# A change to a kernel

A Trainium2 kernel in Tile. Each change is traced through the code before it is run; then its result is given, and at the end why.

## The inputs

From the reference program:

~~~python
D_MODEL = 1024
BATCH = 1
SEQ = 128
DEPTH = 2
DEC_BATCH = 1
DEC_SEQ = 512
PAST_LEN = 128
GRID_W = 64
MIX_WIDTH = D_MODEL
GROUP_W = MIX_WIDTH // 4
A_HEAD_DIM = 64
A_Q_HEADS = GROUP_W // A_HEAD_DIM
A_KV_HEADS = A_Q_HEADS // 2
B_HEADS = 4
B_V_DIM = GROUP_W // B_HEADS
B_QK_DIM = B_V_DIM // 2
POOL_WINDOWS = (2, 4, 8, 16)
C_GROUPS = len(POOL_WINDOWS)
C_GROUP_DIM = GROUP_W // C_GROUPS
CHUNK = 128
D_GROUPS = 4
D_GROUP_DIM = GROUP_W // D_GROUPS
D_FF = -(-8 * D_MODEL // (3 * 256)) * 256
N_MOD = 6
QBLOCK = 128
RMS_EPS = 1e-6
ROPE_THETA = 10000.0
IN_SIZES = [A_Q_HEADS * A_HEAD_DIM, A_KV_HEADS * A_HEAD_DIM, A_KV_HEADS * A_HEAD_DIM,
            B_HEADS * 2 * B_QK_DIM, B_HEADS * 2 * B_QK_DIM, B_HEADS * B_V_DIM,
            GROUP_W, 2 * GROUP_W]
IN_WIDTH = sum(IN_SIZES)
IN_SPLITS = [int(v) for v in np.cumsum(IN_SIZES)[:-1]]
kernel_name = "hybrid_diffusion_prefix_step"
~~~

The reference program's inputs, by name, type and shape:

~~~text
x_prompt: float32 [1, 128, 1024]
x_sample: float32 [1, 512, 1024]
cache_a_k: float32 [1, 2, 128, 2, 64]
cache_a_v: float32 [1, 2, 128, 2, 64]
cache_b_k: float32 [1, 2, 128, 4, 2, 32]
cache_b_v: float32 [1, 2, 128, 4, 64]
c: float32 [1, 1024]
c_ctx: float32 [1024]
w_mod: float32 [2, 1024, 6144]
b_mod: float32 [2, 6144]
g_pre_mix: float32 [2, 1024]
g_post_mix: float32 [2, 1024]
g_pre_ffn: float32 [2, 1024]
g_post_ffn: float32 [2, 1024]
w_in: float32 [2, 1024, 2048]
w_out: float32 [2, 1024, 1024]
a_q_norm: float32 [2, 64]
a_k_norm: float32 [2, 64]
b_lq1: float32 [2, 32]
b_lk1: float32 [2, 32]
b_lq2: float32 [2, 32]
b_lk2: float32 [2, 32]
b_subln: float32 [2, 64]
c_w: float32 [2, 4, 64, 64]
c_scale: float32 [2, 256]
d_v_norm: float32 [2, 256]
d_ws: float32 [2, 4, 128, 128]
d_bs: float32 [2, 4, 128]
w_gate: float32 [2, 1024, 2816]
w_up: float32 [2, 1024, 2816]
w_down: float32 [2, 2816, 1024]
~~~

## The kernel

This version passes the check below. Parts that the changes do not touch are left out, as marked.

~~~python
import math
from contextlib import ExitStack, contextmanager
import concourse.bass as bass
import concourse.tile as tile
from concourse import mybir
from concourse.masks import make_identity
F32 = mybir.dt.float32
F32R = mybir.dt.float32r
AF = mybir.ActivationFunctionType
ALU = mybir.AluOpType
AX = mybir.AxisListType
PSUM = bass.MemoryType.PSUM
D = 1024
NT = 5
TOK = NT * 128
KT = D // 128
DEPTH = 2
DFF = 2816
NF = DFF // 128
HALVES = [(0, 256), (256, 384)]
GROUPS = [list(range(0, 8)), list(range(8, 16)), list(range(16, 22))]
EPS = 1e-6
NP = 7
HP = 0
LAG = 2
PACE = 2
OH = 1
TX = 2
QX = (0, 2)
LC = 2
FIRST = ('s2', 'go', 'pt', 's2')
XRE = (0, 1)
PSA = 0
EARLY = (0, 0)
GV = (0, 1, 2, 3, 4)
WO2 = lambda s: [s.V, s.G]
SEQ = 'C B001 B101 B201 B301 B023 B123 B223 B323 B04 B14 B24 B34 A G001234 G101234 T0 T1 F T234'
GX = ''
PTE = (0, 0, 0)
NS = 8
NHL = 6
MB = 2
AE = (0, 0, 0, 0, 0, 0)
AF2 = (1, 1, 1, 1, 1, 1)
MODE = ((4, 3), (2, 5))
ESTEP = ((0, 0, 0, 0, 0), (1, 2, 2, 2, 1), (2, 2, 2, 2, 2))
GAP0 = 9
GAP = 2
PSV = 1
MODV = lambda i, k: k % 2
PTT = (3, 4)
TGO = 3
CG = (1,)
SB = 1.0 / math.sqrt(32.0)
EN = {'rb': 'VGV', 'ra': 'VGV', 'ra2': 'VGV', 'ksb': 'V', 'sqb': 'V', 'sqa': 'V', 'ksa': 'V', 'kca': 'G', 'w0': 'VG', 'w1': 'VVGV', 'w2': 'VVG', 'w3': 'VG', 'wo': 'GV', 'wd': 'V', 'wg': 'GV', 'pn': 'VG', 'pnf': 'VG', 'pvb': 'V', 'pva': 'G', 'ek': 'V', 'eq': 'S', 'eqa': 'V', 'eka': 'V', 'cx': 'V', 'dz': 'G', 'oc': 'S', 'pf': 'G', 'gm': 'GG', 'pm': 'V', 'w2h': 'G'}
class Kernel:
    def e(self, k, i=0):
        return getattr(self, EN[k][i])
    def es(self, k):
        return [getattr(self, x) for x in EN[k]]
    def copy(self, k, out, src):
        if EN[k] == "S":
            self.S.activation(out, src, AF.Copy)
        else:
            self.e(k).tensor_copy(out, src)
    def __init__(self, tc, es, a):
        self.tc, self.nc, self.a = tc, tc.nc, a
        nc = tc.nc
        self.V, self.G, self.S, self.T, self.SY = nc.vector, nc.gpsimd, nc.scalar, nc.tensor, nc.sync
        self.cp = es.enter_context(tc.tile_pool(name="cp", bufs=1))
        self.wp = es.enter_context(tc.tile_pool(name="wp", bufs=1))
        self.st = es.enter_context(tc.tile_pool(name="st", bufs=4))
        self.pa = es.enter_context(tc.tile_pool(name="pa", bufs=1))
        self.pp = es.enter_context(tc.tile_pool(name="pp", bufs=1, space=PSUM))
        self.n = 0
        self.rot = 0
    def nm(self, s):
        self.n += 1
        return f"{s}_{self.n}"
    def tl(self, pool, shape, tag, bufs=None, dt=F32):
        kw = {} if bufs is None else {"bufs": bufs}
        return pool.tile(shape, dt, tag=tag, name=self.nm(tag), **kw)
    STAT = {"ss": 4, "rs": 6, "ss6": 2, "rs6": 2, "ss8": 2, "rs8": 2, "ss2": 5, "nm": 4, "sm": 4, "rv": 4,
            "rb": 3, "d2": 1}
    def stat(self, n, tag):
        return self.tl(self.st, [128, n], tag, self.STAT[tag])
    PS = {"s2": 2, "pt": 2, "o": 1, "g": 1}
    def p(self, tag):
        return self.tl(self.pp, [128, 2, 512] if tag == "s2" else [128, 512], tag, self.PS[tag])
    def pg(self):
        self.rot ^= 1
        return self.p("go"[self.rot])
    def pair(self, tag):
        if tag == "s2":
            p = self.p(tag)
            return [p[:, 0], p[:, 1]]
        return [self.p(t) for t in (("g", "o") if tag == "go" else (tag, tag))]
    def sub_lo(self, eng, lo, src, hi):
        eng.tensor_tensor(lo, src, hi.bitcast(F32), op=ALU.subtract)
    def split(self, hi, lo, src, eng=None, hi_eng=None):
        if hi_eng is None or hi_eng is self.S:
            self.S.activation(hi, src, AF.Copy)
        else:
            hi_eng.tensor_scalar(hi, src, 1.0, None, op0=ALU.mult)
        self.sub_lo(eng or self.V, lo, src, hi)
    def rstd(self, out, ss, n, eps=EPS, more=None):
        if more is None:
            self.V.tensor_scalar(out, ss, n * eps, None, op0=ALU.add)
        else:
            self.V.tensor_scalar(out, ss, more, n * eps, op0=ALU.add, op1=ALU.add)
        self.G.tensor_tensor(out, out, self.mhalf[:, :out.shape[-1]], op=ALU.pow)
    def rstd2(self, ss):
        r = self.stat(1, "rs")
        self.rstd(r, ss[:, 0:1], D, more=ss[:, 1:2])
        return r
    def mark(self, engines):
        traced, out = self.nc.cur_bb.bb.instructions, []
        for e in engines:
            out.append(next(i for i in reversed(traced) if i.engine == e.engine))
        return out
    @contextmanager
    def behind(self, mark):
        with ExitStack() as es:
            for i in mark:
                es.enter_context(self.tc.issue_after(i))
            yield
    def step(self, gen, n, mark):
        with self.behind(mark):
            for _ in range(n):
                if next(gen, self) is self:
                    return False
        return True
    def chunk(self, src, engs, hi_eng=None):
        raw = self.tl(self.wp, [128, 1024], "raw", 3)
        self.SY.dma_start(raw, src)
        out = []
        for j in range(2):
            h = self.tl(self.wp, [128, 512], "wh", 8, F32R)
            l = self.tl(self.wp, [128, 512], "wl", 8, F32R)
            self.split(h, l, raw[:, j * 512:(j + 1) * 512], engs[j % len(engs)], hi_eng)
            out.append((h, l))
        return out
    def unit(self, srcs, engs, hi_eng=None):
        return [w for s in srcs for w in self.chunk(s, engs, hi_eng)]
    def mm3(self, out, a, b, first, last):
        ah, al = a
        bh, bl = b
        self.T.matmul(out, ah, bh, start=first, stop=False)
        self.T.matmul(out, ah, bl, start=False, stop=False)
        self.T.matmul(out, al, bh, start=False, stop=last)
    def hT(self, k, lo, n):
        if k >= KT:
            return self.AT[:, 0, k - KT, lo:lo + n], self.AT[:, 1, k - KT, lo:lo + n]
        return self.hTh[:, k, lo:lo + n], self.hTl[:, k, lo:lo + n]
    def gemm_tile(self, out, t, w, ks):
        for i, k in enumerate(ks):
            self.mm3(out, self.hT(k, t * 128, 128), w[i], i == 0, i == len(ks) - 1)
    def consts(self):
        nc, cp, V, G, SY, a = self.nc, self.cp, self.V, self.G, self.SY, self.a
        t = lambda shape, tag, dt=F32: self.tl(cp, shape, tag, 1, dt)
        self.c2 = t([128, 2 * KT + 30], "c2")
        V.memset(self.c2, 0.0)
        cc = self.c2[:, 0:2 * KT]
        SY.dma_start(cc, a["c2"])
        th = self.tl(self.wp, [128, 2 * KT], "raw", 3)
        self.S.activation(th, cc, AF.Tanh, scale=0.5)
        V.scalar_tensor_tensor(cc, th, 1.0, cc, op0=ALU.add, op1=ALU.mult)
        V.tensor_scalar(cc, cc, 0.5, None, op0=ALU.mult)
        self.identr = t([128, 128], "identr", F32R)
        id0 = self.tl(self.wp, [128, 1024], "raw", 3)[:, 0:128]
        make_identity(nc, id0)
        V.tensor_copy(self.identr, id0)
        self.ident = self.identr.bitcast(F32)
        self.fold = t([128, 64], "fold")
        V.tensor_tensor(self.fold, self.ident[:, 0:64], self.ident[:, 64:128], op=ALU.add)
        self.mhalf = t([128, 20], "mhalf")
        G.memset(self.mhalf, -0.5)
        self.hTh = t([128, KT, TOK], "hTh", F32R)
        self.hTl = t([128, KT, TOK], "hTl", F32R)
        self.ropeB = t([128, 2, NT, 32], "ropeB")
        self.invcnt = t([128, NT, 4], "invcnt")
        self.gA = t([128, 4, NT, 64], "gA")
        self.mc = t([128, DEPTH, 4, KT, 2], "mc")
        bg = self.tl(self.wp, [128, 1024], "raw", 3)[:, 0:128]
        SY.dma_start(bg, a["mod_bg"])
        p = self.p("pt")[:, 0:128]
        self.T.transpose(p, bg, self.ident)
        self.bgc = t([128, 128], "bgc")
        self.S.activation(self.bgc, p, AF.Copy)
        V.tensor_scalar(self.bgc[:, 96:128], self.bgc[:, 96:128], math.sqrt(D), None, op0=ALU.mult)
    def late_consts(self):
        self.SY.dma_start(self.ropeB, self.a["ropeB"])
        self.SY.dma_start(self.invcnt, self.a["invcnt"])
    COLS = {0: 0, 1: 1, 3: 2, 4: 3}
    def mod_finish(self, l, pair, w, base, p, al, bank):
        V, SY, T, a = self.V, self.SY, self.T, self.a
        nb = w // 128
        p = p[:, 0:w]
        cols = [v for v in range(2) if pair[v] in self.COLS]
        if cols:
            b = al("b")[:, 0:w]
            self.S.activation(b, p, AF.Copy)
            q = bank()[:, 0:w]
            for k in range(nb):
                T.transpose(q[:, k * 128:(k + 1) * 128], b[:, k * 128:(k + 1) * 128], self.ident)
            q = q.rearrange("p (k v h r) -> p v h k r", v=2, h=2, r=32)
        for v in cols:
            i, k0 = pair[v], base // 128
            m = self.mc[:, l, self.COLS[i], k0:k0 + 2 * nb, :].rearrange("p (h k) c -> p h k c", h=2)
            col = lambda j: self.bgc[:, j + k0:j + k0 + 2 * nb].rearrange("p (h k) -> p h k", h=2).unsqueeze(3) \
                .to_broadcast([128, 2, nb, 2])
            V.tensor_tensor(m, q[:, v, :, :, 0:2], col(48 * l + 8 * i), op=ALU.add)
            if i % 3 == 1:
                V.scalar_tensor_tensor(m, m, 1.0, col(96 + 16 * (i // 3) + 8 * l), op0=ALU.add, op1=ALU.mult)
        if len(cols) == 2:
            return
        bias, g = al("b")[:, 0:w], al("b")[:, 0:w]
        part = [(v, h, slice(64 * v + 32 * h, 64 * v + 32 * h + 32), base + h * w)
                for v in range(2) if v not in cols for h in range(2)]
        for v, h, r, c in part:
            i = pair[v]
            SY.dma_start(bias[r], a["b_mod"][l:l + 1, i * D + c:i * D + c + w].to_broadcast([32, w]))
            SY.dma_start(g[r], a[{2: "g_post_mix", 5: "g_post_ffn"}[i]][l:l + 1, c:c + w].to_broadcast([32, w]))
        r = slice(part[0][2].start, part[-1][2].stop)
        V.tensor_tensor(bias[r], p[r], bias[r], op=ALU.add)
        V.scalar_tensor_tensor(bias[r], bias[r], math.sqrt(D), g[r], op0=ALU.mult, op1=ALU.mult)
        for v, h, r, c in part:
            SY.dma_start(a["mrow"][l, pair[v], :, c:c + w], bias[r.start:r.start + 2])
    def mod(self, l, pair, al, p, bank, part=0, parts=1):
        n = D // parts
        w = n // 2
        src = self.a["w_mod"][l].rearrange("(k p) (i n) -> p k i n", p=128, n=D)[:, :, :, part * n:(part + 1) * n]
        for k0 in range(0, KT, 2):
            if parts == 1:
                raw = [None, None]
            else:
                x = al("raw").rearrange("p (k v n) -> p k v n", k=2, v=2)
                raw = [[x[:, k, v] for v in range(2)] for k in range(2)]
                for k in range(2):
                    self.SY.dma_start(x[:, k], src[:, k0 + k, pair[0]:pair[0] + 2])
            for k in range(2):
                if parts == 1:
                    raw[k] = [al("raw") for _ in range(2)]
                    for v in range(2):
                        self.SY.dma_start(raw[k][v], src[:, k0 + k, pair[v]])
                for j in range(4):
                    c = 2 * (k0 + k)
                    self.T.matmul(p[32 * j:32 * j + 32, 0:w], self.c2[:, c:c + 32],
                                  raw[k][j // 2][:, j % 2 * w:(j % 2 + 1) * w], start=c == 0, stop=c == 2 * KT - 2)
                if parts == 1:
                    yield
            if parts > 1:
                yield
        self.mod_finish(l, pair, w, part * n, p, al, bank)
        yield
    def s(self):
        return self.tl(self.pa, [128, 512], "s", NS)
    def ring(self, slots):
        n = -1
        while True:
            n += 1
            x = slots[n % len(slots)]
            yield x() if callable(x) else x
    def raw_slot(self, tag, bufs):
        return lambda: self.tl(self.pa, [128, 1024], tag, bufs)
    def mod_alloc(self, raw):
        def al(what, dt=F32):
            return next(raw) if what == "raw" else self.tl(self.pa, [128, 512], "s", NS, dt)
        return al
    def row(self, l, i, c, tile_):
        self.SY.dma_start(tile_, self.a["mrow"][l, i, c:c + 1, :].to_broadcast([128, D]))
        return tile_
    def prestat(self, xt, sq, junk):
        ss = self.stat(2, "ss")
        x = xt[:, 512:1024]
        self.S.activation(sq, xt[:, 0:512], AF.Square, accum_out=ss[:, 0:1])
        if PSA:
            self.S.activation(junk, x, AF.Square, accum_out=ss[:, 1:2])
        else:
            self.V.scalar_tensor_tensor(junk, x, 1.0, x, op0=ALU.mult, op1=ALU.mult, accum_out=ss[:, 1:2])
        return self.rstd2(ss)
    def pre_t(self, xt, r, i, xr, p):
        if XRE[i]:
            self.S.activation(xr, xt[:, i * 512:(i + 1) * 512], AF.Copy, scale=r)
        else:
            self.V.tensor_scalar(xr, xt[:, i * 512:(i + 1) * 512], r, None, op0=ALU.mult)
        p = p.rearrange("p (k n) -> p k n", n=128)
        for k in range(4):
            self.T.transpose(p[:, k, :], xr[:, k * 128:(k + 1) * 128], self.ident)
        return p
    def modulate(self, l, j, t, i, p, ht, eng):
        c = t // 4
        ht = ht.rearrange("p (k n) -> p k n", n=128)
        for k in range(4):
            m = lambda v: self.mc[:, l, v, 4 * i + k, c:c + 1]
            if MODV(i, k):
                self.S.activation(ht[:, k, :], p[:, k, :], AF.Identity, scale=m(j + 1), bias=m(j))
            else:
                self.V.tensor_scalar(ht[:, k, :], p[:, k, :], m(j + 1), m(j), op0=ALU.mult, op1=ALU.add)
        sl = slice(t * 128, (t + 1) * 128)
        self.split(self.hTh[:, 4 * i:4 * i + 4, sl], self.hTl[:, 4 * i:4 * i + 4, sl], ht, eng)
    def prenorm(self, l, j, t, xt, sq, work, tag, engs):
        r = self.prestat(xt, sq, work[1])
        p = self.pair(tag)
        for i in range(2):
            self.modulate(l, j, t, i, self.pre_t(xt, r, i, work[i], p[i]), work[i], engs[i])
    def postnorm(self, m, ss, grow, xt, dst, mul, cut=False):
        mul[0].tensor_tensor(m[0], m[0], grow[:, 0:512], op=ALU.mult)
        r = self.rstd2(ss)
        mul[1].tensor_tensor(m[1], m[1], grow[:, 512:1024], op=ALU.mult)
        for i in range(2):
            sl = slice(i * 512, (i + 1) * 512)
            self.V.scalar_tensor_tensor(xt[:, sl], m[i], r, xt[:, sl], op0=ALU.mult, op1=ALU.add)
            if cut:
                self.SY.dma_start(dst[:, sl], xt[:, sl])
        if not cut:
            self.SY.dma_start(dst, xt)
    def ytile(self, p, nq=0):
        y = self.ptile()[:, 0:512]
        if nq:
            self.S.activation(y[:, 0:nq], p[:, 0:nq], AF.Copy, scale=SB)
        self.S.activation(y[:, nq:], p[:, nq:], AF.Copy)
        return y
    def rope(self, out, src, cos, sin, ns, hd, tmp, e1, e2, e3):
        q = hd // 4
        s3 = src.rearrange("p (s d) -> p s d", d=hd)
        o3 = out.rearrange("p (s d) -> p s d", d=hd)
        sv = src.rearrange("p (s h two e) -> p s h two e", h=2, two=2, e=q)
        tv = tmp.rearrange("p (s h two e) -> p s h two e", h=2, two=2, e=q)
        sn = sin.rearrange("p (h two e) -> p h two e", h=2, two=2)
        for j in range(2):
            e1.tensor_tensor(tv[:, :, :, j, :], sv[:, :, :, 1 - j, :],
                             sn[:, :, j, :].unsqueeze(1).to_broadcast([128, ns, 2, q]), op=ALU.mult)
        e2.tensor_tensor(o3, s3, cos.unsqueeze(1).to_broadcast([128, ns, hd]), op=ALU.mult)
        e3.tensor_tensor(out, out, tmp, op=ALU.add)
    def k_stack_b(self, k3):
        stk = self.stk()
        sv = stk.rearrange("p s (a b e) -> p s a b e", a=2, e=32)
        kb = k3.unsqueeze(2).to_broadcast([128, 4, 2, 32])
        self.S.activation(sv[:, :, :, 0, :], kb, AF.Copy)
        self.sub_lo(self.e("ksb"), sv[:, :, :, 1, :], kb, sv[:, :, :, 0, :])
        return stk
    def trans_r(self, stk, p):
        p = p.rearrange("p (b c) -> p b c", c=128)
        for i in range(4):
            self.T.transpose(p[:, i, :].bitcast(F32R), stk[:, i, :], self.identr)
        return p
    def stk(self):
        return self.tl(self.pa, [128, 4, 128], "s", NS, F32R)
    def prep_b(self, l, t, y):
        S, V, G = self.S, self.V, self.G
        m1 = self.tl(self.pa, [128, 512], "s", NS)
        m2 = self.tl(self.pa, [128, 512], "s", NS)
        self.rope(m1, y, self.ropeB[:, 0, t], self.ropeB[:, 1, t], 16, 32, m2, *self.es("rb"))
        if t == 4:
            self.SY.dma_start(self.a["new_b_k"][0, l].rearrange("s h j e -> s (h j e)"), m1[:, 256:512])
        for j in range(2):
            pk, pq = self.pair("s2")
            sk = self.k_stack_b(m1[:, 256 + 128 * j:384 + 128 * j].rearrange("p (s e) -> p s e", e=32))
            p = self.trans_r(sk, pk)
# ... lines 361 to 364 left out
            sv = sq.rearrange("p s (a e) -> p s a e", e=32)
            S.activation(sv[:, :, 0:2, :], q3, AF.Copy)
            self.sub_lo(self.e("sqb"), sv[:, :, 2:4, :], q3, sv[:, :, 0:2, :])
            p = self.trans_r(sq, pq)
            self.copy("eq", self.sets[("B", j)][0][:, :, t * 128:(t + 1) * 128], p)
    def cache_b(self, l):
        c = self.tl(self.pa, [128, 512], "s", NS)
        self.SY.dma_start(c[:, 0:256], self.a["cache_b_k"][0, l].rearrange("s h j e -> s (h j e)"))
        self.SY.dma_start(c[:, 256:512], self.a["cache_b_v"][0, l].rearrange("s h e -> s (h e)"))
        for j in range(2):
            sk = self.k_stack_b(c[:, 128 * j:128 * j + 128].rearrange("p (s e) -> p s e", e=32))
            p = self.trans_r(sk, self.p("pt"))
            self.sets[("B", j)] = ((self.hTh, self.hTl)[j][:, 0:4],
                                   self.tl(self.pa, [128, 4, TOK + 128], "kt", 2, F32R))
            self.S.activation(self.sets[("B", j)][1][:, :, 0:128], p, AF.Copy)
        self.put_v(self.VB, 0, c[:, 256:512], self.G)
    def put_v(self, vt, s, y, eng):
        y = y.rearrange("p (h e) -> p h e", e=64)
        if eng is self.S:
            eng.activation(vt[:, s], y, AF.Copy)
        else:
            eng.tensor_copy(vt[:, s], y)
    def k_stack_a(self, sk, k, eng):
        sv = sk.rearrange("p (g s) (a e) -> p g s a e", s=2, e=64)
        kb = k.rearrange("p (g e) -> p g e", e=64).unsqueeze(2).to_broadcast([128, 2, 2, 64])
        self.S.activation(sv[:, :, 0], kb, AF.Copy)
        self.sub_lo(eng, sv[:, :, 1], kb, sv[:, :, 0])
    def cache_a(self, l):
        c = self.tl(self.pa, [128, 512], "s", NS)
        self.SY.dma_start(c[:, 0:128], self.a["cache_a_k"][0, l].rearrange("s h e -> s (h e)"))
        self.SY.dma_start(c[:, 128:256], self.a["cache_a_v"][0, l].rearrange("s h e -> s (h e)"))
        sk = self.stk()
        self.k_stack_a(sk, c[:, 0:128], self.e("kca"))
        self.put_v(self.VA, 0, c[:, 128:256], self.G)
        self.sets["A"] = (self.tl(self.pa, [128, 4, TOK], "qa", 1, F32R),
                          self.tl(self.pa, [128, 4, TOK + 128], "ka", 1, F32R))
        self.S.activation(self.sets["A"][1][:, :, 0:128], self.trans_r(sk, self.p("pt")), AF.Copy)
    def prep_a(self, l, t, y):
        S, V, G = self.S, self.V, self.G
# ... lines 404 to 412 left out
        V.tensor_tensor(x3, x3, rs.unsqueeze(2).to_broadcast([128, 6, 64]), op=ALU.mult)
# ... lines 414 to 425 left out
        qt, kt = self.sets["A"]
# ... lines 427 to 431 left out
    def att1(self, key, t, rv):
        T, V, S = self.T, self.V, self.S
# ... lines 434 to 439 left out
        P = [self.ptile(), self.ptile()]
# ... lines 441 to 480 left out
        return P[:1]
    def ptile(self):
        return self.tl(self.pa, [128, 640], "P", NP)
    def att2(self, key, ts, pos, rv):
        T, S = self.T, self.S
# ... lines 486 to 489 left out
        PT = self.tl(self.pa, [128, 5, 256], "PT", 4)
# ... lines 491 to 517 left out
    def subln(self, ts):
        n = len(ts) * 4
        m = self.mixB[:, ts[0]:ts[-1] + 1].rearrange("p t (h e) -> p (t h) e", e=64)
        sq = self.ptile()[:, 0:n * 64].rearrange("p (n e) -> p n e", e=64)
        self.S.activation(sq, m, AF.Square)
        ss = self.stat(8, "ss8")[:, :n]
        self.V.tensor_reduce(ss, sq, axis=AX.X, op=ALU.add)
        rs = self.stat(8, "rs8")[:, :n]
        self.rstd(rs, ss, 64)
        self.e("gm").tensor_tensor(m, m, rs.unsqueeze(2).to_broadcast([128, n, 64]), op=ALU.mult)
        self.e("gm", 1).tensor_tensor(m, m, self.gsub.unsqueeze(1).to_broadcast([128, n, 64]), op=ALU.mult)
    def pool_a(self, t):
        T, V, S = self.T, self.V, self.S
# ... lines 531 to 556 left out
    def pool_b(self, t, ph, pl):
        o = self.p("pt")
        for pr in range(2):
            c = slice(pr * 128, (pr + 1) * 128)
            self.mm3(o[:, c], (ph[:, pr, :], pl[:, pr, :]), (self.wch[:, c], self.wcl[:, c]), True, True)
        self.V.tensor_tensor(self.mixC[:, t].rearrange("p (g e) -> p g e", e=64),
                             o[:, 0:256].rearrange("p (g e) -> p g e", e=64),
                             self.invcnt[:, t].unsqueeze(2).to_broadcast([128, 4, 64]), op=ALU.mult)
        self.e("pm").tensor_tensor(self.mixC[:, t], self.mixC[:, t], self.cscale, op=ALU.mult)
    def prep_d(self, t, p):
        S, V, G = self.S, self.V, self.G
        y = self.tl(self.pa, [128, 512], "s", NS)
        S.activation(y, p, AF.Square)
        V.tensor_scalar(y, y, 0.044715, 1.0, op0=ALU.mult, op1=ALU.add)
        V.tensor_tensor(y, y, p, op=ALU.mult)
        S.activation(y, y, AF.Tanh, scale=math.sqrt(2.0 / math.pi))
# ... lines 573 to 579 left out
        V.scalar_tensor_tensor(v, v, r, self.gv, op0=ALU.mult, op1=ALU.mult)
        self.split(self.vh[:, t], self.vl[:, t], v, self.e("dz"))
    def gating(self):
        T, V = self.T, self.V
        for g in range(4):
            c = slice(g * 64, (g + 1) * 64)
            w = slice(g * 128, (g + 1) * 128)
            p = self.p("pt")
            o = p[:, 0:320].rearrange("p (t c) -> p t c", c=64)
            self.mm3(o, (self.ws[:, 0, w], self.ws[:, 1, w]), (self.vh[:, :, c], self.vl[:, :, c]), True, True)
            V.scalar_tensor_tensor(self.u[:, :, c], o, self.bs[:, g:g + 1], self.u[:, :, c],
                                   op0=ALU.add, op1=ALU.mult)
    def mix_t(self, parts, ts, k0):
        n = len(ts)
        p = self.p("g")[:, 0:len(parts) * n * 128].rearrange("p (k c) -> p k c", k=len(parts))
        for k, (mix, c) in enumerate(parts):
            for i, t in enumerate(ts):
                self.T.transpose(p[:, k, i * 128:(i + 1) * 128], mix[:, t, c:c + 128], self.ident)
        sl = slice(ts[0] * 128, (ts[-1] + 1) * 128)
        k1 = k0 + len(parts)
        if k0 >= KT:
            self.split(self.AT[:, 0, :, sl], self.AT[:, 1, :, sl], p)
        else:
            self.split(self.hTh[:, k0:k1, sl], self.hTl[:, k0:k1, sl], p)
    def mixer_smalls(self, l):
        SY, V, S, G, a, cp = self.SY, self.V, self.S, self.G, self.a, self.cp
# ... lines 606 to 615 left out
        V.tensor_reduce(d2, pr, axis=AX.X, op=ALU.add)
# ... lines 617 to 635 left out
        V.tensor_scalar(self.gv, self.gv, 16.0, None, op0=ALU.mult)
        self.bs = t([128, 4], "bs")
        SY.dma_start(self.bs, a["bs_t"][l])
        V.tensor_scalar(self.bs, self.bs, 0.5, None, op0=ALU.mult)
    def pool_consts(self, l):
        t = self.tl(self.pa, [128, 1280], "qa", 1, F32R)
        raw = self.tl(self.wp, [128, 1024], "raw", 3)
        self.SY.dma_start(raw[:, 0:640], self.a["band"])
        self.SY.dma_start(raw[:, 640:896], self.a["wc"][l])
        self.S.activation(t[:, 0:640], raw[:, 0:640], AF.Copy)
        self.split(t[:, 640:896], t[:, 896:1152], raw[:, 640:896], self.G)
        self.band = t[:, 0:512]
        self.edge = t[:, 512:640].rearrange("p (k g n) -> p k g n", k=4, g=4)
        self.wch, self.wcl = t[:, 640:896], t[:, 896:1152]
    def gate_consts(self, l):
        self.ws = self.tl(self.pa, [128, 2, 512], "t5", 3, F32R)
        raw = self.tl(self.wp, [128, 1024], "raw", 3)
        self.SY.dma_start(raw[:, 0:512], self.a["ws_t"][l])
        self.S.activation(self.ws[:, 0], raw[:, 0:512], AF.Copy, scale=0.5)
        self.V.scalar_tensor_tensor(self.ws[:, 1], raw[:, 0:512], 0.5, self.ws[:, 0].bitcast(F32),
                                    op0=ALU.mult, op1=ALU.subtract)
    def win(self, l, u, engs):
        return self.unit([self.a["w_in"][l, u, c] for c in range(4)], engs)
    def t5(self, dt=F32):
        return self.tl(self.pa, [128, NT, 256], "t5", 3, dt)
    def mixer_e(self, l, first):
        a, pa = self.a, self.pa
        KS = list(range(KT))
        VG = [self.V, self.G]
        self.sets = {}
        va = self.tl(pa, [128, 6, 6, 64], "VB", 1)
        self.VB, self.VA = va[:, :, 0:4], va[:, :, 4:6]
        pt = lambda dt=F32: self.tl(pa, [128, NT, 256], "PT", 4, dt)
        def bg():
            if l == 0:
                sets = [self.tl(pa, [128, 3, 1024], tag, n) for tag, n in (("kt", 2), ("kt", 2), ("ka", 1))[:3 - bool(ESTEP[2])]]
                al = self.mod_alloc(self.ring([x[:, j] for j in range(3) for x in sets]))
                for pair in MODE:
                    p, q = self.pair("s2")
                    yield from self.mod(0, pair, al, p, lambda: q)
        bg = bg()
        step = lambda n: [next(bg, None) for _ in range(n)]
# ... lines 678 to 731 left out
        for t in range(NT + 1):
            for _ in range(AE[t]):
                self.att(*steps.pop(0))
            if t < NT:
                p = self.p(GX) if GX else self.pg()
                self.gemm_tile(p, t, w, KS)
                ys[t] = self.ytile(p, 256)
            if t >= 1:
                self.prep_b(l, t - 1, ys[t - 1])
            for _ in range(min(AF2[t], len(steps))):
                self.att(*steps.pop(0))
        for x in steps:
            self.att(*x)
    def att(self, key=None, ts=None):
        if key is not None:
            rv = self.stat(4, "rv")
            self.todo.append((key, ts, [p for i, t in enumerate(ts)
                                        for p in self.att1(key, t, rv[:, 2 * i:2 * i + 2])], rv))
        if self.todo and (key is None or len(self.todo) > LAG):
            d = self.todo.pop(0)
            self.att2(*d)
            if d[0] == ("B", 3):
                self.subln(d[1])
    def mixer_t(self, l, xsrc, xdst):
        a, pa, S, V, G = self.a, self.pa, self.S, self.V, self.G
        self.mixB = self.t5()
        m, ws, w, late = [], {}, {}, {}
        def flush(kind, ts):
            while any(d[0][0] == kind and set(d[1]) & set(ts) for d in self.todo):
                self.att()
        def start():
            for t in range(NT):
                self.mix_t([(self.mixC, 0), (self.mixC, 128), (self.u, 0), (self.u, 128)], [t], 4)
            m.extend([self.s() for _ in range(2)] for _ in range(4))
            mp = self.tl(pa, [128, 1024], "t5", 3)
            m.append([mp[:, 0:512], mp[:, 512:1024]])
        def outputs_a():
            flush("A", range(NT))
            self.AT = self.tl(pa, [128, 2, 2, TOK], "qa", 1, F32R)
            for t in range(0, NT, 2):
                self.mix_t([(self.mixA, 0), (self.mixA, 128)], range(t, min(t + 2, NT)), KT)
        def early(n, t):
            if n not in w:
                w[n] = self.unit([a["w_out"][l, n, c] for c in ((0, 1), (0, 1, 3))[EARLY[n]]], self.es("wo"))
            p = self.p("g")
            self.gemm_tile(p, t, w[n], [4, 5, 6, 7, 8, 9][:4 + 2 * EARLY[n]])
            S.activation(m[t][n], p, AF.Copy)
        def tail(t):
            if not late:
                late["w"] = [self.unit([a["w_out"][l, n, c] for c in ((3, 2), (2,))[EARLY[n]]], WO2(self), self.e('w2h'))
                             for n in range(2)]
                big = self.tl(pa, [128, 3, 1024], "ka", 1)
                late["g"] = [self.row(l, 2, c, big[:, c]) for c in range(2)]
                late["x"] = [big[:, 2]] + [self.tl(pa, [128, 1024], "PT", 4) for _ in range(TX)]
            flush("B", [t])
            ss = self.stat(2, "ss2")
            self.mix_t([(self.mixB, 0), (self.mixB, 128)], [t], 2)
            xt = late["x"][t % (1 + TX)]
            self.SY.dma_start(xt, xsrc(t))
            for n in range(2):
                p = self.p("go"[n if t >= TGO else 0])
                self.gemm_tile(p, t, late["w"][n], [8, 9, 2, 3][2 * EARLY[n]:])
                V.tensor_tensor(m[t][n], p, m[t][n], op=ALU.add)
                S.activation(self.ptile()[:, 0:512], m[t][n], AF.Square, accum_out=ss[:, n:n + 1])
            self.postnorm(m[t], ss, late["g"][t // 4], xt, xdst(t), (self.e("pf"), V if t in GV else G))
            self.prenorm(l, 2, t, xt, self.ptile()[:, 0:512], m[t], "pt" if t in PTT else "s2", self.es("pn"))
        for x in SEQ.split():
            if x[0] == "B":
                self.att(("B", int(x[1])), tuple(int(c) for c in x[2:]))
            elif x == "F":
                while self.todo:
                    self.att()
            elif x == "C":
                start()
            elif x == "A":
                outputs_a()
            elif x[0] == "G":
                for t in x[2:]:
                    early(int(x[1]), int(t))
            elif x[0] == "T":
                for t in x[1:]:
                    tail(int(t))
    def ffn(self, l, xsrc, xdst, last):
        a, T, V, S, G, pa = self.a, self.T, self.V, self.S, self.G, self.pa
        big = [self.tl(pa, [128, 3, 1024], tag, n) for tag, n in (("kt", 2), ("kt", 2), ("ka", 1))]
        acc = [big[1][:, 0], big[1][:, 1], big[1][:, 2], big[0][:, 0], big[0][:, 1]]
        rows = [big[2][:, 0], big[2][:, 1]]
        xs = [big[0][:, 2], big[2][:, 2]]
        vb = self.tl(pa, [128, 2, 2, 640], "VB", 1, F32R)
        fts = self.ring([lambda: self.tl(pa, [128, 2, 640], "PT", 4, F32R)] * 4 +
                        [lambda: self.tl(pa, [128, 2, 640], "t5", 3, F32R)] * 3 + [vb[:, 0], vb[:, 1]])
        q = self.tl(pa, [128, 2, 1024], "qa", 1)
        if QX[l]:
            xs += [q[:, i] for i in range(QX[l])]
        def mods():
            if l == 0:
                al = self.mod_alloc(self.ring([q[:, 0], q[:, 1]] + xs[:2] + rows))
                for pair in ((1, 0), (4, 3), (2, 5)):
                    yield from self.mod(1, pair, al, self.pg(), self.pg)
        bg = mods()
        mark = self.mark([V, G, S])
        for gi, fs in enumerate(GROUPS):
            ft, w = {}, {}
            def product(f, hf, banks):
                n0, nn = HALVES[hf]
                for j, p in enumerate(banks):
                    for k in range(KT):
                        wh, wl = w[f][j][k // 4]
                        c = slice((k % 4) * 128, (k % 4 + 1) * 128)
                        self.mm3(p[:, :nn], (wh[:, c], wl[:, c]), self.hT(k, n0, nn), k == 0, k == KT - 1)
                gp, up = (p[:, :nn] for p in banks)
                ta = self.ptile()[:, :nn]
                sl = slice(n0, n0 + nn)
                S.activation(ta, gp, AF.Tanh, scale=0.5)
                V.scalar_tensor_tensor(ta, ta, 1.0, gp, op0=ALU.add, op1=ALU.mult)
                V.scalar_tensor_tensor(ta, ta, 0.5, up, op0=ALU.mult, op1=ALU.mult)
                self.split(ft[f][:, 0, sl], ft[f][:, 1, sl], ta)
            order = [(f, hf) for f in fs for hf in range(2)]
            if gi == 0:
                order[:4] = [(0, 0), (1, 0), (0, 1), (1, 1)]
                first = list(FIRST)
                self.n3 = 2
            for f, hf in order:
                if hf == 0:
                    w[f] = [self.chunk(a[nme][l, f], self.es("wg")) for nme in ("w_gate", "w_up")]
                    ft[f] = next(fts)
                product(f, hf, self.pair(first.pop(0) if first else ("s2", "s2", "pt")[self.n3 % 3]))
                self.n3 += 1
                if hf:
                    self.step(bg, PACE, mark)
            lastg = gi == len(GROUPS) - 1
            if lastg:
                self.step(bg, 99, mark)
                rows = [self.row(l, 5, c, rows[c]) for c in range(2)]
                ss = [self.stat(2, "ss2") for _ in range(NT)]
            for n in range(2):
                w = self.unit([a["w_down"][l, n, fp] for fp in range(fs[0] // 2, fs[-1] // 2 + 1)], self.es("wd"))
                sl = slice(n * 512, (n + 1) * 512)
                for t in range(NT):
                    c = slice(t * 128, (t + 1) * 128)
                    parts = LC if lastg and last and n == 1 and t == NT - 1 else 1
                    for q in range(parts):
                        p = self.pg()[:, 0:512 // parts]
                        b = slice(q * 512 // parts, (q + 1) * 512 // parts)
                        y = acc[t][:, n * 512 + b.start:n * 512 + b.stop]
                        for i, f in enumerate(fs):
                            self.mm3(p, (ft[f][:, 0, c], ft[f][:, 1, c]), [x[:, b] for x in w[i]],
                                     i == 0, i == len(fs) - 1)
                        if gi == 0:
                            S.activation(y, p, AF.Copy)
                        else:
                            V.tensor_tensor(y, p, y, op=ALU.add)
                    if lastg:
                        S.activation(self.s(), acc[t][:, sl], AF.Square, accum_out=ss[t][:, n:n + 1])
                        if n == 1:
                            xt = xs[t % len(xs)]
                            self.SY.dma_start(xt, xsrc(t))
                            h = [acc[t][:, 0:512], acc[t][:, 512:1024]]
                            self.postnorm(h, ss[t], rows[t // 4], xt, xdst(t), (G, V), OH and last)
                            if not last:
                                self.prenorm(l + 1, 0, t, xt, self.s(), h, ("s2", "s2", "pt")[t % 3], self.es("pnf"))
    def start(self, xin):
        self.consts()
        pa = self.pa
        xs = [self.tl(pa, [128, 3, 1024], "kt", 2) for _ in range(2)]
        xT = [self.tl(pa, [128, 4, TOK], tag, 1) for tag in ("ka", "qa")]
        for t in range(NT):
            xt = xs[t // 3][:, t % 3]
            self.SY.dma_start(xt, xin(t))
            r = self.prestat(xt, self.s(), self.s())
            pp = self.pair("s2")
            for i in range(2):
                p = self.pre_t(xt, r, i, xt[:, i * 512:(i + 1) * 512], pp[i])
                self.S.activation(xT[i][:, :, t * 128:(t + 1) * 128], p, AF.Copy)
        vb = self.tl(pa, [128, 3, 1024], "VB", 1)
        al = self.mod_alloc(self.ring([self.raw_slot("PT", 4)] * 4 + [self.raw_slot("t5", 3)] * 3 +
                                      [vb[:, 0], vb[:, 1], vb[:, 2]]))
        win = lambda c: self.chunk(self.a["w_in"][0, 0, c], [self.V, self.G])
        def products(k):
            for t in range(NT):
                self.mm3(out[t], self.hT(k, t * 128, 128), w[k], k == 0, k == KT - 1)
        w, todo = [], []
        acc, (q, last) = self.pair("s2"), self.pair("s2")
        out = self.pair("go") + self.pair("pt") + [last]
        for i in range(4):
            bank = lambda: q[:, 128 * i:128 * i + 128]
            for _ in self.mod(0, (0, 1), al, acc[i % 2], bank, i, 4):
                pass
            w += win(i)
# ... lines 921 to 923 left out
            for k in todo:
                for t0, n in ((0, 512), (512, 128)):
                    sl = slice(t0, t0 + n)
                    ht = self.s()[:, :n]
                    m = lambda v: self.mc[:, 0, v, k, t0 // 512:t0 // 512 + 1]
                    self.V.tensor_scalar(ht, xT[k // 4][:, k % 4, sl], m(1), m(0), op0=ALU.mult, op1=ALU.add)
                    self.split(self.hTh[:, k, sl], self.hTl[:, k, sl], ht, self.V if k % 2 else self.G)
        for k in todo:
            products(k)
        self.late_consts()
        return out
    def run(self):
        tc, a = self.tc, self.a
        xin = lambda t: a["x_sample"][0, t * 128:(t + 1) * 128, :] if t < 4 else a["x_prompt"][0]
        xout = lambda t: a["ys"][0, t * 128:(t + 1) * 128, :] if t < 4 else a["yp"][0]
        scr = lambda i: (lambda t: a["xscr"][i, t])
        first = self.start(xin)
        for l in range(DEPTH):
            last = l == DEPTH - 1
            self.mixer_e(l, None if l else first)
            self.mixer_t(l, scr(1) if l else xin, scr(2 * l))
            self.ffn(l, scr(2 * l), xout if last else scr(1), last)
def build(nc, args):
    with tile.TileContext(nc, schedule_with_timeline_sim=True) as tc, ExitStack() as es:
        Kernel(tc, es, args).run()
def _consts(np):
    def table(hd):
# ... lines 951 to 986 left out
def _layout(np, i):
    L = DEPTH
# ... lines 989 to 1000 left out
    rows = lambda w: w.reshape(L, 4, 2, 128, 512).transpose(0, 1, 3, 2, 4).reshape(L, 4, 128, 1024)
# ... lines 1002 to 1019 left out
_OUTS = [("yp", (1, 128, 1024)), ("ys", (1, 512, 1024)), ("new_a_k", (1, 2, 128, 2, 64)),
         ("new_a_v", (1, 2, 128, 2, 64)), ("new_b_k", (1, 2, 128, 4, 2, 32)), ("new_b_v", (1, 2, 128, 4, 64))]
def kernel(**inputs):
# ... lines 1023 to 1027 left out
    for name, x in _layout(np, {k: np.asarray(v) for k, v in inputs.items()}).items():
        arrays[f"in_{name}"] = x
        args[name] = nc.dram_tensor(f"in_{name}", x.shape, mybir.dt.from_np(x.dtype), kind="ExternalInput").ap()
    for name, shape in _OUTS:
        args[name] = nc.dram_tensor(f"out_{name}", shape, F32, kind="ExternalOutput").ap()
    args["mrow"] = nc.dram_tensor("mrow", (DEPTH, 6, 2, D), F32).ap()
    args["xscr"] = nc.dram_tensor("xscr", (3, NT, 128, D), F32).ap()
# ... lines 1035 to 1038 left out
~~~

## The check

Each version is built for the chip and then run in the instruction-level simulator with its race detector on. The run must end, and the outputs must be finite and agree with the reference within bounds. A version can fail by a data race, a semaphore race, a deadlock, NaN or inf, wrong values, a read of memory that it has not written, or a refusal by the build. The simulator fills memory that was never written with NaN and refuses most reads of bytes that still belong to an earlier tile. Tile gives a tile its slot at its first write; tiles of one tag take their slots in the order in which the code first writes them, while other ready work may be reordered; a deadlock over slots is found when the kernel is built.

## Change 1, to the kernel above

~~~diff
--- before.py
+++ after.py
@@ -17,8 +17,8 @@
 DEPTH = 2
 DFF = 2816
 NF = DFF // 128
-HALVES = [(0, 256), (256, 384)]
-GROUPS = [list(range(0, 8)), list(range(8, 16)), list(range(16, 22))]
+HT = TOK // 2
+GROUPS = [[0, 1, 2], [3, 4, 5], [6, 7, 8], [9, 10]]
 EPS = 1e-6
 NP = 7
 HP = 0
@@ -26,9 +26,7 @@
 PACE = 2
 OH = 1
 TX = 2
-QX = (0, 2)
 LC = 2
-FIRST = ('s2', 'go', 'pt', 's2')
 XRE = (0, 1)
 PSA = 0
 EARLY = (0, 0)
@@ -226,6 +224,16 @@
         V.scalar_tensor_tensor(bias[r], bias[r], math.sqrt(D), g[r], op0=ALU.mult, op1=ALU.mult)
         for v, h, r, c in part:
             SY.dma_start(a["mrow"][l, pair[v], :, c:c + w], bias[r.start:r.start + 2])
+    def mod_s(self, l, pair, p, bank):
+        src = self.a["w_mod"][l].rearrange("(k p) (i n) -> p k i n", p=128, n=D)
+        for k in range(KT):
+            for j in range(4):
+                raw = self.s()
+                self.SY.dma_start(raw, src[:, k, pair[j // 2], j % 2 * 512:(j % 2 + 1) * 512])
+                self.T.matmul(p[32 * j:32 * j + 32], self.c2[:, 2 * k:2 * k + 32], raw, start=k == 0, stop=k == KT - 1)
+            yield
+        self.mod_finish(l, pair, 512, 0, p, lambda what: self.s(), bank)
+        yield
     def mod(self, l, pair, al, p, bank, part=0, parts=1):
         n = D // parts
         w = n // 2
@@ -288,7 +296,7 @@
         for k in range(4):
             self.T.transpose(p[:, k, :], xr[:, k * 128:(k + 1) * 128], self.ident)
         return p
-    def modulate(self, l, j, t, i, p, ht, eng):
+    def modulate(self, l, j, t, i, p, ht, eng, stop=TOK):
         c = t // 4
         ht = ht.rearrange("p (k n) -> p k n", n=128)
         for k in range(4):
@@ -297,13 +305,16 @@
                 self.S.activation(ht[:, k, :], p[:, k, :], AF.Identity, scale=m(j + 1), bias=m(j))
             else:
                 self.V.tensor_scalar(ht[:, k, :], p[:, k, :], m(j + 1), m(j), op0=ALU.mult, op1=ALU.add)
-        sl = slice(t * 128, (t + 1) * 128)
-        self.split(self.hTh[:, 4 * i:4 * i + 4, sl], self.hTl[:, 4 * i:4 * i + 4, sl], ht, eng)
+        sl = slice(t * 128, min((t + 1) * 128, stop))
+        n = sl.stop - sl.start
+        if n > 0:
+            self.split(self.hTh[:, 4 * i:4 * i + 4, sl], self.hTl[:, 4 * i:4 * i + 4, sl], ht[:, :, 0:n], eng)
     def prenorm(self, l, j, t, xt, sq, work, tag, engs):
         r = self.prestat(xt, sq, work[1])
         p = self.pair(tag)
         for i in range(2):
-            self.modulate(l, j, t, i, self.pre_t(xt, r, i, work[i], p[i]), work[i], engs[i])
+            self.modulate(l, j, t, i, self.pre_t(xt, r, i, work[i], p[i]), work[i], engs[i],
+                          HT if j == 2 and i == 0 else TOK)
     def postnorm(self, m, ss, grow, xt, dst, mul, cut=False):
         mul[0].tensor_tensor(m[0], m[0], grow[:, 0:512], op=ALU.mult)
         r = self.rstd2(ss)
@@ -795,6 +806,8 @@
                 S.activation(self.ptile()[:, 0:512], m[t][n], AF.Square, accum_out=ss[:, n:n + 1])
             self.postnorm(m[t], ss, late["g"][t // 4], xt, xdst(t), (self.e("pf"), V if t in GV else G))
             self.prenorm(l, 2, t, xt, self.ptile()[:, 0:512], m[t], "pt" if t in PTT else "s2", self.es("pn"))
+            if t >= 3:
+                self.combine(m, t)
         for x in SEQ.split():
             if x[0] == "B":
                 self.att(("B", int(x[1])), tuple(int(c) for c in x[2:]))
@@ -811,61 +824,143 @@
             elif x[0] == "T":
                 for t in x[1:]:
                     tail(int(t))
+    def combine(self, m, t):
+        V, G = self.V, self.G
+        if t == 3:
+            s2, s3 = (self.tl(self.pa, [128, 2, 4, HT], "kt", 2, F32R) for _ in range(2))
+            s4 = [self.tl(self.pa, [128, 4, HT], "PT", 4, F32R) for _ in range(2)]
+            h, l = self.hTh, self.hTl
+            self.ops = {1: (h[:, 0:4, 0:HT], l[:, 0:4, 0:HT]), 2: (h[:, 4:8, 0:HT], l[:, 4:8, 0:HT]),
+                        4: (h[:, 4:8, HT:TOK], l[:, 4:8, HT:TOK]), 5: (h[:, 0:4, HT:TOK], l[:, 0:4, HT:TOK]),
+                        6: (s2[:, 0], s2[:, 1]), 7: (s3[:, 0], s3[:, 1]), 3: s4}
+        c = 0 if t == 3 else 192
+        while c < (192 if t == 3 else HT):
+            def q(col, i):
+                return m[col // 128][i].rearrange("p (k n) -> p k n", n=128)[:, :, col % 128:col % 128 + 64]
+            a11, a12, a21, a22 = q(c, 0), q(c, 1), q(c + HT, 0), q(c + HT, 1)
+            w = self.ptile()[:, 0:512].rearrange("p (a k n) -> p a k n", a=2, k=4)
+            out = lambda n: [x[:, :, c:c + 64] for x in self.ops[n]]
+            x = self.ptile()[:, 0:512].rearrange("p (a k n) -> p a k n", a=2, k=4)
+            V.tensor_tensor(w[:, 0], a21, a22, op=ALU.add)
+            G.tensor_tensor(x[:, 0], a11, a21, op=ALU.subtract)
+            self.split(*out(5), w[:, 0], V)
+            V.tensor_tensor(w[:, 1], w[:, 0], a11, op=ALU.subtract)
+            self.split(*out(6), w[:, 1], V)
+            G.tensor_tensor(x[:, 1], a12, w[:, 1], op=ALU.subtract)
+            self.split(*out(7), x[:, 0], V)
+            self.split(*out(3), x[:, 1], V)
+            c += 64
+    def wpiece(self, src, eng):
+        h = self.tl(self.wp, [128, 512], "wh", 8, F32R)
+        l = self.tl(self.wp, [128, 512], "wl", 8, F32R)
+        self.split(h, l, src, eng)
+        return h, l
+    def wunit(self, w, pair):
+        V, G = self.V, self.G
+        raw = []
+        for f in (2 * pair, 2 * pair + 1):
+            raw.append(self.tl(self.wp, [128, 1024], "raw", 3))
+            self.SY.dma_start(raw[-1], w[f])
+        (b11, b21), (b12, b22) = ((x[:, 0:512], x[:, 512:1024]) for x in raw)
+        d = {1: self.wpiece(b11, V)}
+        def diff(a, b, e):
+            o = self.s()
+            e.tensor_tensor(o, a, b, op=ALU.subtract)
+            return o
+        t1 = diff(b12, b11, V)
+        t2 = diff(b22, t1, V)
+        d[6] = self.wpiece(t2, V)
+        d[2] = self.wpiece(b21, G)
+        t3 = diff(b22, b12, G)
+        t4 = diff(b21, t2, G)
+        d[7] = self.wpiece(t3, V)
+        d[5] = self.wpiece(t1, V)
+        d[4] = self.wpiece(t4, G)
+        d[3] = self.wpiece(b22, V)
+        return d
+    def fproduct(self, w, n, bank, first=True, last=True):
+        ah, al = self.ops[n]
+        wh, wl = w[n]
+        for k in range(4):
+            c = slice(k * 128, (k + 1) * 128)
+            a, b = (wh[:, c], wl[:, c]), (ah[:, k, :], al[:, k, :])
+            o = bank[:, 0:HT]
+            self.T.matmul(o, a[0], b[0], start=first and k == 0, stop=False, skip_group_check=True)
+            self.T.matmul(o, a[0], b[1], start=False, stop=False, skip_group_check=True)
+            self.T.matmul(o, a[1], b[0], start=False, stop=last and k == 3, skip_group_check=True)
+    def funit(self, w, bank):
+        V, S = self.V, self.S
+        n = slice(0, HT)
+        h = slice(HT, TOK)
+        a, b = bank(), bank()
+        g1, g2, xu = self.ptile(), self.ptile(), self.ptile()
+        self.fproduct(w, 1, a, last=False)
+        S.activation(g1[:, n], a[:, n], AF.Copy)
+        self.fproduct(w, 6, b)
+        V.tensor_tensor(xu[:, n], b[:, n], g1[:, n], op=ALU.add)
+        self.fproduct(w, 2, a, first=False)
+        d = bank()
+        self.fproduct(w, 7, d)
+        V.tensor_tensor(xu[:, h], d[:, n], xu[:, n], op=ALU.add)
+        c = bank()
+        self.fproduct(w, 5, c, last=False)
+        V.tensor_tensor(g2[:, h], c[:, n], xu[:, h], op=ALU.add)
+        e = bank()
+        self.fproduct(w, 4, e)
+        V.tensor_tensor(g1[:, h], e[:, n], xu[:, h], op=ALU.add)
+        self.fproduct(w, 3, c, first=False)
+        V.tensor_tensor(g2[:, n], c[:, n], xu[:, n], op=ALU.add)
+        return a[:, n], g1[:, h], g2
     def ffn(self, l, xsrc, xdst, last):
         a, T, V, S, G, pa = self.a, self.T, self.V, self.S, self.G, self.pa
-        big = [self.tl(pa, [128, 3, 1024], tag, n) for tag, n in (("kt", 2), ("kt", 2), ("ka", 1))]
-        acc = [big[1][:, 0], big[1][:, 1], big[1][:, 2], big[0][:, 0], big[0][:, 1]]
-        rows = [big[2][:, 0], big[2][:, 1]]
-        xs = [big[0][:, 2], big[2][:, 2]]
-        vb = self.tl(pa, [128, 2, 2, 640], "VB", 1, F32R)
-        fts = self.ring([lambda: self.tl(pa, [128, 2, 640], "PT", 4, F32R)] * 4 +
-                        [lambda: self.tl(pa, [128, 2, 640], "t5", 3, F32R)] * 3 + [vb[:, 0], vb[:, 1]])
-        q = self.tl(pa, [128, 2, 1024], "qa", 1)
-        if QX[l]:
-            xs += [q[:, i] for i in range(QX[l])]
+        acc = [x[:, i] for tag, n in (("qa", 2), ("VB", 3))
+               for x in [self.tl(pa, [128, n, 1024], tag, 1)] for i in range(n)]
+        ka = self.tl(pa, [128, 2, 2, 640], "ka", 1, F32R)
+        slot = lambda tag, n: (lambda: self.tl(pa, [128, 2, 640], tag, n, F32R))
+        fts = self.ring([slot("t5", 3)] * 3 + [slot("PT", 4)] * 2 + [ka[:, 0], ka[:, 1]])
+        two = [self.tl(self.pp, [128, 2, 512], "s2", 2) for _ in range(2)] + [self.p("pt") for _ in range(2)]
+        banks = self.ring([two[0][:, 0], two[0][:, 1], two[1][:, 0], two[1][:, 1], two[2], two[3]])
+        bank = lambda: next(banks)
         def mods():
             if l == 0:
-                al = self.mod_alloc(self.ring([q[:, 0], q[:, 1]] + xs[:2] + rows))
                 for pair in ((1, 0), (4, 3), (2, 5)):
-                    yield from self.mod(1, pair, al, self.pg(), self.pg)
+                    yield from self.mod_s(1, pair, self.pg(), self.pg)
         bg = mods()
         mark = self.mark([V, G, S])
-        for gi, fs in enumerate(GROUPS):
-            ft, w = {}, {}
-            def product(f, hf, banks):
-                n0, nn = HALVES[hf]
-                for j, p in enumerate(banks):
-                    for k in range(KT):
-                        wh, wl = w[f][j][k // 4]
-                        c = slice((k % 4) * 128, (k % 4 + 1) * 128)
-                        self.mm3(p[:, :nn], (wh[:, c], wl[:, c]), self.hT(k, n0, nn), k == 0, k == KT - 1)
-                gp, up = (p[:, :nn] for p in banks)
-                ta = self.ptile()[:, :nn]
-                sl = slice(n0, n0 + nn)
-                S.activation(ta, gp, AF.Tanh, scale=0.5)
-                V.scalar_tensor_tensor(ta, ta, 1.0, gp, op0=ALU.add, op1=ALU.mult)
-                V.scalar_tensor_tensor(ta, ta, 0.5, up, op0=ALU.mult, op1=ALU.mult)
-                self.split(ft[f][:, 0, sl], ft[f][:, 1, sl], ta)
-            order = [(f, hf) for f in fs for hf in range(2)]
-            if gi == 0:
-                order[:4] = [(0, 0), (1, 0), (0, 1), (1, 1)]
-                first = list(FIRST)
-                self.n3 = 2
-            for f, hf in order:
-                if hf == 0:
-                    w[f] = [self.chunk(a[nme][l, f], self.es("wg")) for nme in ("w_gate", "w_up")]
-                    ft[f] = next(fts)
-                product(f, hf, self.pair(first.pop(0) if first else ("s2", "s2", "pt")[self.n3 % 3]))
-                self.n3 += 1
-                if hf:
-                    self.step(bg, PACE, mark)
+        ft = {}
+        def gate(pair):
+            c11, c21, c2 = self.funit(self.wunit(a["w_gate"][l], pair), bank)
+            t1, t2 = self.ptile(), self.ptile()
+            out = []
+            for o, c in ((t1[:, 0:HT], c11), (t1[:, HT:TOK], c21), (t2, c2)):
+                S.activation(o, c, AF.Tanh, scale=0.5)
+                V.scalar_tensor_tensor(o, o, 1.0, c, op0=ALU.add, op1=ALU.mult)
+                out.append(o)
+            return t1, t2, out
+        def up(pair, t1, t2, out):
+            for o, c in zip(out, self.funit(self.wunit(a["w_up"][l], pair), bank)):
+                V.scalar_tensor_tensor(o, o, 0.5, c, op0=ALU.mult, op1=ALU.mult)
+            for f, t in ((2 * pair, t1), (2 * pair + 1, t2)):
+                ft[f] = next(fts)
+                self.split(ft[f][:, 0], ft[f][:, 1], t)
+        held = gate(0)
+        for gi, ps in enumerate(GROUPS):
             lastg = gi == len(GROUPS) - 1
+            for pair in ps:
+                if pair != ps[0]:
+                    held = gate(pair)
+                self.step(bg, PACE, mark)
+                up(pair, *held)
+                self.step(bg, PACE, mark)
+            self.step(bg, 99 if lastg else 0, mark)
+            fs = [f for pair in ps for f in (2 * pair, 2 * pair + 1)]
             if lastg:
-                self.step(bg, 99, mark)
-                rows = [self.row(l, 5, c, rows[c]) for c in range(2)]
+                rows = [self.row(l, 5, c, self.tl(pa, [128, 1024], "t5", 3)) for c in range(2)]
                 ss = [self.stat(2, "ss2") for _ in range(NT)]
+            else:
+                held = gate(GROUPS[gi + 1][0])
             for n in range(2):
-                w = self.unit([a["w_down"][l, n, fp] for fp in range(fs[0] // 2, fs[-1] // 2 + 1)], self.es("wd"))
+                w = self.unit([a["w_down"][l, n, pair] for pair in ps], self.es("wd"))
                 sl = slice(n * 512, (n + 1) * 512)
                 for t in range(NT):
                     c = slice(t * 128, (t + 1) * 128)
@@ -884,7 +979,7 @@
                     if lastg:
                         S.activation(self.s(), acc[t][:, sl], AF.Square, accum_out=ss[t][:, n:n + 1])
                         if n == 1:
-                            xt = xs[t % len(xs)]
+                            xt = self.tl(self.wp, [128, 1024], "raw", 3)
                             self.SY.dma_start(xt, xsrc(t))
                             h = [acc[t][:, 0:512], acc[t][:, 512:1024]]
                             self.postnorm(h, ss[t], rows[t // 4], xt, xdst(t), (G, V), OH and last)
~~~

### Trace

1. Hunks in order.
- Constants: `HT = 320`, `GROUPS` lists 11 column pairs, `QX` and `FIRST` go.
- `mod_s`: raw weights from tag "s" (`NS = 8`), accumulates in one `pg()` tile, 9 yields.
- `modulate`, `prenorm`: for `j == 2, i == 0`, `hTh/hTl[:, 0:4]` are written only below token 320.
- `tail`: `combine` at t = 3, 4.
- `combine`: reads `m`; writes `hT[:, 0:4, 320:640]`, two "kt" tiles, two "PT" tiles.
- `wpiece`, `wunit`: 2 "raw", 7 "wh", 7 "wl", 4 "s" per unit.
- `fproduct`, `funit`: 5 PSUM banks, 3 "P" tiles.
- `ffn`: new `acc`, `fts` ring of 7, bank ring of 6, new loop and pacing of `bg`.
- `xt` moves to "raw".

2. Is the algebra right? `combine` gives op5 = a21+a22, op6 = op5−a11, op7 = a11−a21, op3 = a12−op6; ops 1, 2, 4 are a11, a12, a22. `wunit` gives t1 = b12−b11, t2 = b22−t1, t3 = b22−b12, t4 = b21−t2. The old `w[f][j][k // 4]` confirms that columns 0:512 of a raw tile hold k = 0..3. In `funit`: `a` = P1+P2 = C11; `xu[:, n]` = P1+P6; `xu[:, h]` adds P7; `g2[:, h]` adds P5, which is C22; `g1[:, h]` adds a22·t4, the negated Winograd term, which is C21; `g2[:, n]` = P5+P3+P1+P6 = C12. `t1` holds column 2·pair and `t2` column 2·pair+1. The identities hold.

3. Who writes what `combine` reads? `modulate` fills all 128 tokens of `work[i] = m[t][i]`; only the split is cut. At t = 3, c = 0, 64, 128 and c+320 = 320, 384, 448, which are tiles 0, 0, 1 and 2, 3, 3. At t = 4, c = 192, 256 and 512, 576, which are tiles 1, 2 and 4, 4. All are written by then. The cut gives t = 2 `slice(256, 320)`; t = 3 gives n = −64, skipped by `if n > 0`.

4. Does op5 overwrite live data? `mix_t(..., [t], 2)` puts mixB in `hT[:, 2:4]` for tile t, and `gemm_tile` reads it earlier in the same `tail`. `combine(m, 3)` writes tokens 320..511 only; tile 4's 512..639 are written after its gemm. No live operand is lost.

5. PSUM in `funit`. Five banks from a ring of six are distinct within a unit, and 320 fp32 fit a bank. `start` clears bits only in its own bank, so `a` and `c` still accumulate with `first=False`. The Trainium skill, "PSUM — Partial Sum Buffer", allows a synchronised read in the middle of a group; Tile orders that read against the next matmul on the tile. GpSimd operands (`m`, `x`, `w`, raw, "s") are all SBUF. What `skip_group_check` does, the Trainium skill does not say.

6. Slots for "P", `fts`, "s2". At most `t1, t2, g1, g2, xu` are needed together, 5 of 7. The ring runs: f0..5 = t5, t5, t5, PT, PT, ka0; f6..11 = ka1, t5×3, PT×2; f12..17 = ka0, ka1, t5×3, PT; f18..21 = PT, ka0, ka1, t5. "PT" is 2 (`s4`) + 2 = 4. The last group has f21 plus two `rows` = 3 "t5". The `two` tiles are last read in `up(10)`, before `prenorm` asks for "s2" or "pt". New tiles stay within existing tag sizes ("VB" `[128, 3, 1024]` already appears in `start`).

7. `m[0..3]` now hold all 8 "s" slots until `combine`. `F` runs `att2` between T1 and T2; its lines are left out, so whether it takes an "s" tile is not settled here.

8. Pacing of `bg`, layer 0. Each pair steps 2+2, so group 0 makes 12 steps, and `self.step(bg, 99 if lastg else 0, mark)` adds none. Steps 1..9 finish pair (1, 0). Step 10 evaluates `self.pg()` for pair (4, 3), and steps 10, 11, 12 write k = 0, 1, 2. That tile `p` holds the only slot of its tag (`PS`: "o": 1, "g": 1) until `mod_finish` reads it.

9. The down projection of group 0 follows with `p = self.pg()[:, 0:512 // parts]`. `rot` alternates, so t = 0 takes the other tag and t = 1 of n = 0 needs the slot held in step 8. Can the rest of `mod_s` be pulled ahead to free it? The old schedule had the same overlap (16 steps, stopped after k = 6), but its raws were slices of existing tiles and no printed "s" tile stood between, so the remainder could run early. The new code needs its own trace.

10. Code order of tag "s" after group 0: raws of k = 3, 4; then `up(3)` → `wunit` → `t1, t2, t3, t4`; then raws of k = 5, 6; `gate(4)` diffs; k = 7; the finish. Tiles of a tag are first written in code order, so the k = 5 raw comes after `t1 = diff(b12, b11, V)` of `up(3)`. That `t1` reads both raw tiles, `w_up[6]` and `w_up[7]`.

11. Tag "raw" (3 slots), in code order: three chunks for n = 0, three for n = 1, then `w_up[6]`, `w_up[7]`. Tag "wh" has 8 slots. The pieces of `gate(3)` free after their products. The n = 0 unit takes 6, each read by `w[i]` for every t up to 4, so none frees while t = 1 is blocked. The first n = 1 chunk takes the last 2 and frees its raw slot. The second and third chunks keep their raw slots, since their `split` has no "wh" slot. One raw slot remains; `w_up[6]` takes it and `w_up[7]` gets none.

12. The cycle: down t = 1 waits for the PSUM slot → `mod_finish` of (4, 3) → matmul k = 5 → its "s" raw → `t1` of `up(3)` → raw slot for `w_up[7]` → split of the second n = 1 chunk → a "wh" slot → release of the n = 0 unit → down t = 1. `w_up[6]` cannot free its slot either, because `t1` is among its readers. Every edge is data, slot count or tag order, so no reordering breaks it.

13. Remaining places. `xt` in "raw" is written by its DMA before `postnorm` and comes after the two n = 1 chunks of the last group, whose 2·4 = 8 pieces fit "wh". In layer 1 `mods()` yields nothing, so no PSUM slot is held there.

14. Weighing. Values and first reads close in steps 2 to 5. The cycle of step 12 rests on printed lines and holds on every schedule; a slot deadlock is found at build, before any simulation. The open point of step 7 would be a deadlock too. A refusal over the new matmul argument is possible but nothing printed shows it. The forecast is a deadlock reported by the build.

Verdict before the run: it deadlocks (chance of passing: 7 in 100).

### Result

The version deadlocked.

~~~text
DeadlockException: Deadlock detected!
Tile wh_1104_5210 (needed by I-5212, InstActivation from kernel.py::100) is waiting for a slot of tag 'wh' of pool 'wp' (bufs=8); all of that tag's slots are held by wh_1079_5070, wh_1081_5074, wh_1084_5080, wh_1086_5084, wh_1089_5090, wh_1091_5094, wh_1099_5200, wh_1101_5204.
Tile raw_1127_5354 (needed by I-5355, InstDMACopy from kernel.py::863) is waiting for a slot of tag 'raw' of pool 'wp' (bufs=3); all of that tag's slots are held by raw_1103_5208, raw_1108_5218, raw_1126_5352.
Tile g_1094_5118 (needed by I-5119, InstMatmult from kernel.py::146) is waiting for a slot of tag 'g' of pool 'pp' (bufs=1); all of that tag's slots are held by g_1016_4749.
Tile o_1116_5288 (needed by I-5289, InstMatmult from kernel.py::146) is waiting for a slot of tag 'o' of pool 'pp' (bufs=1); all of that tag's slots are held by o_1114_5248.
If the tiles on a line above must be live at the same time, raise bufs= for their tag or give some of them another tag.
  line 1130, in kernel: build(nc, args)
  line 1042, in build: with tile.TileContext(nc, schedule_with_timeline_sim=True) as tc, ExitStack() as es:
~~~

## Trying a fix

Steps 8 to 12 found this fault. `g_1016` is the pair (4, 3) accumulator; `g_1094` is the down tile waiting for it. The "wh" line is step 11's second n = 1 chunk, `raw_1127` is `w_up[7]`, and `raw_1126` is `w_up[6]`.

~~~diff
--- before.py
+++ after.py
@@ -953,5 +953,5 @@
                 up(pair, *held)
                 self.step(bg, PACE, mark)
-            self.step(bg, 99 if lastg else 0, mark)
+            self.step(bg, 99 if lastg else 6, mark)
             fs = [f for pair in ps for f in (2 * pair, 2 * pair + 1)]
             if lastg:
~~~

Group 0 now makes 12 + 6 = 18 steps, exactly two pairs of nine, so `mod_finish` of (4, 3) precedes the down tiles in code. Pair (2, 5) takes steps 19 to 27 before group 1's down projection. Then no modulation accumulator spans a down projection. The message has no "s" line, so step 7's point did not block here. Rounding in the new products and races in parts not yet simulated remain the risk; a pass is likely. Chance of passing: 83 in 100.

The patched version passed the check.

The run confirms that finishing pair (4, 3) before group 0's down projection removes the deadlock, and that the rest of the change passes the simulator; the patched version was not run on a chip. The patch cures the fault. It gives up the chance to run six modulation steps beside that down projection. The 6 fits three pairs at `PACE = 2`, so a change of either needs a new count.

## Why change 1 failed

The rule comes from Tile's allocation: a tile holds its slot until its accesses are done, and, as the check states, tiles of one tag are first written in code order. An accumulator left open in a one-slot tag therefore must not need, for its remaining steps, a tile that queues behind work blocked on that same slot.

The original kernel also paused with a `pg()` tile held, but its raws were slices of existing tiles, so the remainder could run early. With `mod_s` each raw is a new "s" tile, and that protection is gone.

On a chip. The build stops while the instructions are being ordered, so no program exists and nothing reaches a chip.

The trace in hindsight. Step 12 decided it, built on the count in step 8 and the slot counts in step 11, which the message matches. The trace did not list the stalled "o" slot, which is a consequence and not part of the cycle. Step 7 rested on the left-out lines of `att2`; the patched version does not touch them and passes, so that second deadlock does not exist. The doubt over `skip_group_check` in steps 5 and 14 is settled for the build and the simulator in the same way.

To carry over. When a paced generator holds the last free slot of a tag across its yields, as here the one slot of a PSUM tag, count its steps at each loop boundary. If it pauses midway while other code needs that tag, check that its remaining tile writes do not queue, in tag order, behind tiles that depend on the blocked code.
